# A change to a kernel

A Trainium2 kernel in raw Bass. Each change is traced through the code before it is run; then its result is given, and at the end why.

## The inputs

From the reference program:

~~~python
D_MODEL = 2048
BATCH = 1
SEQ = 256
DEPTH = 2
DEC_BATCH = 8
DEC_SEQ = 1
PAST_LEN = 2048
PAGE_SIZE = 128
N_A_LAYERS = DEPTH // 2
N_B_LAYERS = DEPTH - N_A_LAYERS
DN_HEAD_DIM = 128
DN_QK_HEADS = D_MODEL // 128
DN_V_HEADS = 2 * DN_QK_HEADS
DN_KEY_DIM = DN_QK_HEADS * DN_HEAD_DIM
DN_VAL_DIM = DN_V_HEADS * DN_HEAD_DIM
DN_CONV_DIM = 2 * DN_KEY_DIM + DN_VAL_DIM
DN_CONV_W = 4
DN_CHUNK = 64
DN_IN_DIM = DN_CONV_DIM + DN_VAL_DIM + 2 * DN_V_HEADS
SWA_HEAD_DIM = 64
SWA_HEADS = D_MODEL // SWA_HEAD_DIM
SWA_KV_HEADS = SWA_HEADS // 8
SWA_GROUP = SWA_HEADS // SWA_KV_HEADS
SWA_Q_DIM = SWA_HEADS * SWA_HEAD_DIM
SWA_KV_DIM = SWA_KV_HEADS * SWA_HEAD_DIM
WINDOW = 128
ATTN_SCALE = SWA_HEAD_DIM ** -0.5
REL_BUCKETS = 32
REL_MAX_DIST = 128
D_FF = -(-8 * D_MODEL // (3 * 256)) * 256
EPS = 1e-6
kernel_name = 'yoco_gated_deltanet_swa_sink_step'
_drawn_inputs = setup_inputs
def setup_inputs(seed: int = 0) -> dict:
    key = jax.random.key(seed)
    ks = jax.random.split(key, 24)
    def nrm(k, shape, scale):
        return jax.random.normal(k, shape, jnp.float32) * scale
    D = D_MODEL
    dt = jnp.exp(jax.random.uniform(ks[11], (N_A_LAYERS, DN_V_HEADS), jnp.float32,
                                    minval=math.log(1e-3), maxval=math.log(1e-1)))
    return {
        'x_prompt': nrm(ks[0], (BATCH, SEQ, D), 1.0),
        'x_sample': nrm(ks[1], (DEC_BATCH, DEC_SEQ, D), 1.0),
        'state_delta': nrm(ks[2], (N_A_LAYERS, DEC_BATCH, DN_V_HEADS, DN_HEAD_DIM, DN_HEAD_DIM), 0.05),
        'state_conv': nrm(ks[3], (N_A_LAYERS, DEC_BATCH, DN_CONV_W - 1, DN_CONV_DIM), 1.0),
        'cache_k_win': nrm(ks[4], (DEC_BATCH, WINDOW, SWA_KV_HEADS, SWA_HEAD_DIM), 1.0),
        'cache_v_win': nrm(ks[5], (DEC_BATCH, WINDOW, SWA_KV_HEADS, SWA_HEAD_DIM), 1.0),
        'norm_mix': 1.0 + nrm(ks[6], (DEPTH, D), 0.05),
        'norm_ffn': 1.0 + nrm(ks[7], (DEPTH, D), 0.05),
        'w_in_a': nrm(ks[8], (N_A_LAYERS, D, DN_IN_DIM), D ** -0.5),
        'conv_w_a': nrm(ks[9], (N_A_LAYERS, DN_CONV_W, DN_CONV_DIM), DN_CONV_W ** -0.5),
        'a_log': jnp.log(jax.random.uniform(ks[10], (N_A_LAYERS, DN_V_HEADS), jnp.float32, minval=1.0, maxval=16.0)),
        'dt_bias': dt + jnp.log(-jnp.expm1(-dt)),
        'gnorm_a': 1.0 + nrm(ks[12], (N_A_LAYERS, DN_HEAD_DIM), 0.05),
        'w_out_a': nrm(ks[13], (N_A_LAYERS, DN_VAL_DIM, D), DN_VAL_DIM ** -0.5),
        'norm_kv': 1.0 + nrm(ks[14], (D,), 0.05),
        'w_kv': nrm(ks[15], (D, 2 * SWA_KV_DIM), D ** -0.5),
        'w_q_b': nrm(ks[16], (N_B_LAYERS, D, SWA_Q_DIM), D ** -0.5),
        'w_o_b': nrm(ks[17], (N_B_LAYERS, SWA_Q_DIM, D), SWA_Q_DIM ** -0.5),
        'sinks': nrm(ks[18], (N_B_LAYERS, SWA_HEADS), 0.5),
        'rel_bias': nrm(ks[19], (REL_BUCKETS, SWA_HEADS), 0.5),
        'w_gate_up': nrm(ks[20], (DEPTH, D, 2 * D_FF), D ** -0.5),
        'w_down': nrm(ks[21], (DEPTH, D_FF, D), D_FF ** -0.5),
        'norm_final': 1.0 + nrm(ks[22], (D,), 0.05),
    }
def setup_inputs(seed=0):
    import zlib
    import numpy as np
    out = dict(_drawn_inputs(seed))
    spreads = {}
    factors = {'sinks': 6.522}
    for name, (base, spread) in spreads.items():
        noise = np.random.default_rng([zlib.crc32(name.encode()), seed]).standard_normal(out[name].shape)
        drawn = base * np.exp(spread * noise) if base else spread * noise
        out[name] = __import__('jax').numpy.asarray(drawn.astype(out[name].dtype))
    for name, factor in factors.items():
        out[name] = (out[name] * factor).astype(out[name].dtype)
    return out
~~~

## The kernel

This version passes the check below. Parts that the changes do not touch are left out, as marked.

~~~python
from contextlib import ExitStack
import concourse.bass as bass
import numpy as np
from concourse import mybir
ALU = mybir.AluOpType
ACT = mybir.ActivationFunctionType
AX = mybir.AxisListType
F32 = mybir.dt.float32
F32R = mybir.dt.float32r
ds = bass.ds
P = 128
HP = P // 2
QP = P // 4
EPS = 1e-6
CHUNK = 128
RAW = 4
ELEMS = 1024
# ... lines 18 to 36 stand in the diff
    c = np.concatenate([c, h], axis=1)
    dist = 2 * WINDOW - 1 - np.arange(3 * WINDOW)
    exact = BUCKETS // 2
    far = exact + (np.log(np.maximum(dist, exact).astype(np.float32) / exact)
                   / np.log(np.float32(WINDOW / exact)) * (BUCKETS - exact)).astype(np.int32)
    bucket = np.where(dist < exact, dist, np.minimum(far, BUCKETS - 1))
# ... lines 43 to 49 stand in the diff
              w_gate_up, w_down, norm_final, masks_in, buckets_in,
              y_prompt, y_sample, delta_p, conv_p, kwin_p, vwin_p, delta_s, conv_s, kwin_s, vwin_s):
    D = x_prompt.shape[2]
    NP = x_prompt.shape[1]
    NB = x_sample.shape[0]
    T = NP + NB
    KT = D // P
    VH = state_delta.shape[2]
# ... lines 58 to 63 left out
    HD = cache_k.shape[3]
# ... lines 65 to 96 left out
    with ctx:
        def sb(name, shape, dt=F32, stack=ctx):
            return stack.enter_context(nc.sbuf_tensor(name, shape, dt))
        def sem(name):
            return ctx.enter_context(nc.semaphore(name))
        lower = [ctx.enter_context(nc.psum_tensor(f"bank{i}", [P, 512], F32)) for i in range(4)]
        upper = ctx.enter_context(nc.psum_tensor("upper", [P, 4, 512], F32))
        bank = lower + [upper[:, i, :] for i in range(4)]
        B = bank[4:]
# ... lines 106 to 116 stand in the diff
        h_lo = sb("h_lo", [P, KT, T], F32R)
        w_raw = sb("w_raw", [P, RAW, ELEMS])
        w_hi = sb("w_hi", [P, SPL, ELEMS], F32R)
        w_lo = sb("w_lo", [P, SPL, ELEMS], F32R)
        rstd = sb("rstd", [P, T])
        norm_sq = sb("norm_sq", [P, 2, T])
        norm_h = sb("norm_h", [P, 2, T])
        dl = ExitStack()
        with dl:
# ... lines 126 to 133 left out
            tab_eb = sd("tab_eb", [P, VH, 3])
            gc_rows = sd("gc_rows", [VH, NP])
            setup = ExitStack()
            with setup:
# ... lines 138 to 140 left out
                ba = su("ba", [VH, 8, T])
# ... lines 142 to 144 left out
                gb_pad = su("gb_pad", [VH, 2, P])
# ... lines 146 to 158 left out
            with tail:
                def st_(name, shape, dt=F32):
                    return sb(name, shape, dt, tail)
# ... lines 162 to 165 left out
                qk = st_("qk", [P, 2, T])
# ... lines 167 to 174 left out
                Pa = st_("Pa", [P, 4, HP])
# ... lines 176 to 181 left out
                Xm = st_("Xm", [P, 4, HP])
# ... lines 183 to 186 left out
                S1 = st_("S1", [P, 2, P])
                S2 = st_("S2", [P, 2, P])
# ... lines 189 to 203 stand in the diff
                sc_b = st_("sc_b", [P, 4])
                sc_n = st_("sc_n", [P, 2])
                sc_e = st_("sc_e", [P, 4])
                sc_eg = st_("sc_eg", [P, 2, NB])
# ... lines 208 to 214 stand in the diff
            a_hi = sb("a_hi", [P, FT, T], F32R, low)
            a_lo = sb("a_lo", [P, FT, T], F32R, low)
            x_res = sb("x_res", [P, KT, T], F32, low)
            f_pair = sb("f_pair", [P, 4, T], F32, low)
            f_gate, f_h = f_pair[:, 0:2, :], f_pair[:, 2:4, :]
            f_sq = sb("f_sq", [P, 4, T], F32, low)
            part = sb("part", [P, 4, T], F32, low)
# ... lines 222 to 284 left out
        ba_dve = sem("ba_dve")
        tables_done = sem("tables_done")
# ... lines 287 to 323 left out
        qn_ready = sem("qn_ready")
        v_turned = sem("v_turned")
# ... lines 326 to 332 stand in the diff
        et_pre = sem("et_pre")
        et_exp = sem("et_exp")
# ... lines 335 to 343 left out
        seq_pe = sem("seq_pe")
        seq_act = sem("seq_act")
        seq_dve = sem("seq_dve")
        qdec_ready = sem("qdec_ready")
        prompt_state_stored = sem("prompt_state_stored")
        dec_padded = sem("dec_padded")
        dec_pe = sem("dec_pe")
        dec_act = sem("dec_act")
        dec_dve = sem("dec_dve")
        s_loaded = sem("decode_state_landed")
        s_stored = sem("decode_state_stored")
        outer_pe = sem("outer_pe")
        outer_dve = sem("outer_dve")
# ... lines 357 to 416 left out
        def bc(ap, dim, n):
            shape = list(ap.shape)
            return ap.unsqueeze(dim).broadcast_to(shape[:dim] + [n] + shape[dim:])
# ... lines 420 to 431 left out
        def tiles(pe, c, tl, part=None, cut=6, ends=None, own=False):
# ... lines 433 to 493 left out
        def root_act(act, k, bk=0):
            if k:
                nc.scalar.preload_act_table_set("natural_log_exp_and_others")
            nc.scalar.activation(rstd[:, :], bank[bk][:, 0:T], ACT.Ln, bias=bias_c[:, 0:1],
                                 scale=1.0 / D).then_inc(norm_ln, 1)
# ... lines 499 to 799 left out
        def pe_after_delta(pe):
# ... lines 801 to 1014 left out
            def turn_pair(i):
                for b in range(NBLK):
                    for t in range(2):
                        at = (2 * b + t) * P
# ... lines 1019 to 1078 left out
        def _(sp):
# ... lines 1080 to 1180 left out
            def bias_rows_in(g):
                after(sp, p_add, 8 * (g - 1))
                rows = bias_tiles[4 * g:4 * g + 4, :, :]
                src = bass.AP(rows.tensor, rows.offset + WINDOW - 1,
                              [[3 * WINDOW - 1, P], [P * 3 * WINDOW, 4], [1, 2 * WINDOW]])
                sp.dma_start(bias[:, g % 2, :, :], src).then_inc(bias_in, 16)
# ... lines 1187 to 1206 left out
        def _(pool):
            pool.memset(bias_c[:, 0:1], EPS).then_inc(consts_set, 1)
            pool.memset(bias_c[:, 1:2], EPS * EPS * P).then_inc(consts_set, 1)
            pool.memset(gb_pad[:, :, :], 0.0).then_inc(consts_set, 1)
            pool.dma_start(buckets[:, :], buckets_in).then_inc(at_in, 16)
# ... lines 1212 to 1218 stand in the diff
            pool.wait_ge(at_brow, 1)
            pool.dma_start(bias_rows, brow[:, :]).then_inc(at_bst, 16)
            def cached_rows(g):
                after(pool, silu_done, 2 * g)
                after(pool, dec_padded, 5 * g)
                pool.tensor_copy(cacc[:, :, NP:T], prevconv[:, ds(g, 1), :, :]).then_inc(pool_prev, 1)
            def stage(G):
                after(pool, outer_dve, 16 * G)
                pool.tensor_copy(sc_n[:, :], tab_neg[:, ds(2 * G, 2)]).then_inc(staged, 1)
                pool.tensor_copy(sc_eg[:, :, :], row_eg[:, ds(2 * G, 2), :]).then_inc(staged, 1)
                pool.tensor_copy(sc_eb[:, :, :], tab_eb[:, ds(2 * G, 2), :]).then_inc(staged, 1)
# ... lines 1230 to 1238 left out
            def first_inverse(G):
                pool.wait_ge(inv_dve, 15 * G + 1)
                pool.tensor_tensor(Um[:, 0:2, :], bc(ident_h, 1, 2), PaT[:, 0:2, :], ALU.subtract).then_inc(um_ready, 1)
                for b in range(2):
                    at, to = slice(HP * b, HP * (b + 1)), slice(HP * (1 - b), HP * (2 - b))
                    pool.wait_ge(um_ready, 3 * G + (1 + b))
                    pool.tensor_tensor(Um[to, 2:4, :], bc(ident_h[at, :], 1, 2), PaT[at, 2:4, :], ALU.subtract
                                       ).then_inc(um_ready, 1)
# ... lines 1247 to 1265 stand in the diff
                pool.wait_ge(ba_act, 7)
                pool.dma_start(gc_dram, gc_rows[:, :]).then_inc(gc_out, 16)
                pool.wait_ge(gc_out, 16)
# ... lines 1269 to 1275 stand in the diff
            def turn(g, G):
                for j in range(12):
                    if G is not None:
                        if j == 0:
                            stage(G)
                        elif j == 1:
# ... lines 1282 to 1289 stand in the diff
                            stage_gate(g)
                        elif j == 10:
# ... lines 1292 to 1299 left out
        def _(act):
            act.dma_start(ident, masks_in[:, 0:P]).then_inc(ident_in, 16)
# ... lines 1302 to 1314 left out
            for t in range(KT):
                act.wait_ge(x_turned, t + 2)
                nc.scalar.activation(x_first[:, t, 0:NP], bank[t % 4][:, 0:NP], ACT.Copy).then_inc(x_copied, 1)
# ... lines 1318 to 1331 left out
            nc.scalar.activation(ones_r[:, :], ones, ACT.Copy).then_inc(aux_copied, 1)
# ... lines 1333 to 1352 left out
            def write_gates(n):
# ... lines 1354 to 1367 left out
                elif n == 3:
# ... lines 1369 to 1374 left out
                    nc.scalar.activation(tab_neg[:, :], bank[7][:, VH:2 * VH], ACT.Exp).then_inc(ba_act, 1)
                else:
                    act.wait_ge(ba_pe, 4)
                    nc.scalar.activation(row_eg[:, :, :], bank[6][:, 0:VH * NB], ACT.Exp).then_inc(ba_act, 1)
                    at = VH * NB
                    nc.scalar.activation(tab_eb[:, :, 0], bank[6][:, at:at + VH], ACT.Exp).then_inc(ba_act, 1)
                    nc.scalar.activation(tab_eb[:, :, 1], bank[6][:, at + VH:at + 2 * VH], ACT.Copy).then_inc(ba_act, 1)
            def unit_copy(g, u, odd):
                first = isinstance(g, int) and g == 0 and u == 0
                act.wait_ge(w_used, 5 if first else 12 * g + (C_IN + 4 * (u + 1)))
# ... lines 1385 to 1406 left out
                for t in (2 * u, 2 * u + 1):
                    nc.scalar.activation(cacc[:, t, 0:NP], craw[:, t, 0:NP], ACT.Copy,
                                         scale=convw[:, ds(g, 1), t, 0]).then_inc(conv_tap, 1)
            def silu_qk(g, G):
                act.wait_ge(conv_out, 2 * g + 1)
                if G is not None:
# ... lines 1413 to 1419 stand in the diff
                after(act, qn_ready, g)
                nc.scalar.activation(k_sq[:, :], qk[:, 1, :], ACT.Square).then_inc(sq_ready, 1)
# ... lines 1422 to 1428 stand in the diff
                act.wait_ge(unit_copied, 3 * G + 3)
                nc.scalar.activation(zs[:, :, :], zs[:, :, :], ACT.Silu).then_inc(z_done, 1)
            def silu_v(g):
                act.wait_ge(conv_out, 2 * g + 2)
                nc.scalar.activation(vv, vv, ACT.Silu).then_inc(silu_done, 1)
                nc.scalar.preload_act_table_set("natural_log_exp_and_others")
            def early(g, n):
# ... lines 1436 to 1442 left out
                elif n == 22:
# ... lines 1444 to 1446 left out
                    nc.scalar.activation(k_sq[:, :], k_sq[:, :], ACT.Exp, scale=-0.5).then_inc(rn_ready, 1)
# ... lines 1448 to 1450 left out
            def step(G, n):
# ... lines 1452 to 1463 left out
                elif n == 5:
                    act.wait_ge(inv_pe, 12 * G + 2)
                    nc.scalar.activation(twos(Pa), pair23, ACT.Copy).then_inc(inv_act, 1)
# ... lines 1467 to 1471 left out
                elif n == 7:
                    act.wait_ge(inv_pe, 12 * G + 6)
                    nc.scalar.activation(twos(Um), pair23, ACT.Copy).then_inc(inv_act, 1)
                    for b in range(2):
                        at, to = slice(HP * b, HP * (b + 1)), slice(HP * (1 - b), HP * (2 - b))
                        m = nc.scalar.activation(Us[to, :, :], pair23[at, 1, :].rearrange("p (m n) -> p m n", m=2), ACT.Copy)
                    m.then_inc(inv_act, 1)
                elif n == 12:
                    act.wait_ge(inv_pe, 12 * G + 9)
                    for b in range(2):
                        at = slice(HP * b, HP * (b + 1))
                        m = nc.scalar.activation(UF[at, :, at], Um[at, :, :], ACT.Copy)
                    m.then_inc(inv_act, 1)
                elif n == 13:
                    act.wait_ge(inv_dve, 15 * G + 13)
                    nc.scalar.activation(Um[0:HP, 0:2, :], UF[HP:P, 0:2, HP:P], ACT.Copy).then_inc(inv_act, 1)
                    after(act, on_added, G)
                    nc.scalar.activation(q_sq[:, :], qk[:, 0, :], ACT.Square, scale=float(P * EPS ** 0.5)).then_inc(q_sq_ready, 1)
                elif n == 14:
                    act.wait_ge(inv_pe, 12 * G + 12)
                    for b in range(2):
                        m = nc.scalar.activation(UF[0:HP, 2 * b:2 * b + 2, HP:P],
                                                 B[0][HP * b:HP * (b + 1), 0:P].rearrange("p (m n) -> p m n", m=2),
                                                 ACT.Copy, scale=-1.0)
                    m.then_inc(inv_act, 1)
# ... lines 1497 to 1511 stand in the diff
                    act.wait_ge(on_ss, G + 1)
                    for i in range(2):
                        nc.scalar.activation(sqn[:, i, :], B[i][:, 0:T], ACT.Ln, bias=bias_c[:, 1:2],
                                             scale=1.0 / P).then_inc(on_ln, 1)
                    act.wait_ge(on_ln, 2 * G + 2)
                    nc.scalar.activation(sqn[:, :, :], sqn[:, :, :], ACT.Exp, scale=-0.5).then_inc(on_rn, 1)
# ... lines 1518 to 1586 left out
        def _(pe):
# ... lines 1588 to 1621 left out
            def write_gates(n):
                if n == 0:
                    pe.wait_ge(ba_dve, 7)
                    pe.wait_ge(prev_copied, 3)
                    for q_, src in ((0, 6), (1, 1)):
                        for c in range(2):
                            at = (2 * q_ + c) * VH
                            m = nc.tensor.transpose(bank[4][:, at:at + VH], ba[:, src, c * P:(c + 1) * P], ident[0:VH, 0:VH])
                    m.then_inc(ba_pe, 1)
                elif n == 1:
# ... lines 1632 to 1637 left out
                    nc.tensor.matmul(bank[7][:, 0:2 * VH], incl, tok_gb[:, 0, :, :], start=True, stop=True).then_inc(ba_pe, 1)
                else:
                    pe.wait_ge(ba_dve, 10)
                    nc.tensor.matmul(bank[6][:, 0:VH * NB], ones[0:VH, :], dexp[:, :, :], start=True, stop=True)
                    for q_ in range(2):
                        at = VH * NB + q_ * VH
# ... lines 1644 to 1647 left out
            def quarter(b, half_):
                at = HP * b + QP * half_
                return slice(at, at + QP)
            def each4(out, lhsT, rhs_):
                for i in range(2):
                    for b in range(2):
                        for m_ in (i, i + 2):
                            to = block(b if m_ < 2 else 1 - b)
                            mm = nc.tensor.matmul(out[to, m_ // 2, i * HP:(i + 1) * HP], lhsT(m_, b), rhs_(m_, b),
                                                  start=True, stop=True)
                return mm
            def half(t):
# ... lines 1660 to 1670 stand in the diff
                    pe.wait_ge(qn_ready, G + 1)
                    after(pe, outer_dve, 16 * G - 4)
                    for c in range(2):
                        m = nc.tensor.matmul(B[2][:, c * 2 * P:(c + 1) * 2 * P], qk[:, 1, c * P:(c + 1) * P],
                                             qk[:, :, c * P:(c + 1) * P], start=True, stop=True)
# ... lines 1676 to 1678 left out
                    for h in range(2):
                        for c in range(2):
                            at = (2 * h + c) * P
# ... lines 1682 to 1690 left out
                elif n == 4:
# ... lines 1692 to 1694 left out
                    each4(pair01, half(PaT), half(Pa)).then_inc(inv_pe, 1)
# ... lines 1696 to 1703 left out
                elif n == 6:
                    inv(inv_act, 2)
                    inv(inv_dve, 5)
                    each4(pair23, half(PaT), half(Pa)).then_inc(inv_pe, 1)
# ... lines 1708 to 1722 left out
                elif n == 11:
                    inv(inv_dve, 11)
                    for m_ in range(4):
                        for b in range(2):
                            lo, up = quarter(b, 1), quarter(b, 0)
# ... lines 1728 to 1730 left out
                elif n == 12:
                    inv(inv_dve, 12)
                    for m_ in range(4):
                        for b in range(2):
                            lo, up = quarter(b, 1), quarter(b, 0)
# ... lines 1736 to 1738 left out
                elif n == 13:
                    inv(inv_act, 7)
                    inv(inv_dve, 14)
                    for i in range(2):
                        for b in range(2):
                            m_ = 2 * b + i
# ... lines 1745 to 1747 left out
                elif n == 14:
                    inv(inv_act, 8)
                    inv(inv_dve, 15)
                    for i in range(2):
                        for b in range(2):
                            known = UF[block(1), 2 + i, block(1)] if b else Um[block(0), i, :]
                            m = nc.tensor.matmul(B[0][block(b), i * HP:(i + 1) * HP], Xm[block(b), i, :], known,
                                                 start=True, stop=True)
                    m.then_inc(inv_pe, 1)
                elif n == 15:
                    inv(inv_act, 9)
                    for h in range(2):
                        m = nc.tensor.matmul(B[1][:, h * P:(h + 1) * P], UF[:, 2 * h, :], vtok[:, h, 0, :],
# ... lines 1761 to 1769 stand in the diff
                    for h in range(2):
                        m = nc.tensor.matmul(B[2][:, h * NP:h * NP + P], vn[:, h, :], intraT[:, 2 * h, :],
                                             start=True, stop=True)
                    m.then_inc(seq_pe, 1)
                    pe.wait_ge(seq_dve, 7 * G + 2)
                    pe.wait_ge(k_copied, G + 1)
                    nc.tensor.matmul(B[3][:, 0:2 * P], ktok[:, 0, :], vn2[:, :, :], start=True,
# ... lines 1777 to 1790 stand in the diff
                elif n == 18:
                    pe.wait_ge(seq_dve, 7 * G + 4)
                    for h in range(2):
# ... lines 1794 to 1801 stand in the diff
                    for h in range(2):
                        out = B[2][:, h * NP + P:(h + 1) * NP]
                        nc.tensor.matmul(out, S1[:, h, :], qdec[:, h, :], start=True, stop=False)
                        m = nc.tensor.matmul(out, vn[:, h, :], intraT[:, 2 * h + 1, :], start=False, stop=True)
                    m.then_inc(seq_pe, 1)
# ... lines 1807 to 1830 stand in the diff
                    for i in range(2):
                        m = nc.tensor.matmul(B[i][:, 0:T], ones, sqn[:, i, :], start=True, stop=True)
                    m.then_inc(on_ss, 1)
            def early(g, G):
                pe.wait_ge(sq_ready, 3 * g + 3)
# ... lines 1836 to 1843 stand in the diff
            def turn(g, G):
                for j in range(12):
# ... lines 1846 to 1899 left out
        def _(dve):
            tt, ts, stt = nc.vector.tensor_tensor, nc.vector.tensor_scalar, nc.vector.scalar_tensor_tensor
# ... lines 1902 to 1930 left out
            def conv_state(n):
# ... lines 1932 to 1935 left out
                else:
# ... lines 1937 to 1939 left out
                    nc.vector.tensor_reduce(prevconv[:, :, 2:4, :], pc[:, 2 * KT:CT, :, :].rearrange(
                        "p (g t) b r -> p g t b r", t=2), AX.X, ALU.add).then_inc(prev_dve, 2)
            def write_gates(n):
                if n == 0:
                    dve.wait_ge(ba_act, 1)
                    ts(ba[:, 3, :], ba[:, 0, :], 1.0, None, ALU.add).then_inc(ba_dve, 1)
                    dve.wait_ge(ba_dve, 1)
                    nc.vector.reciprocal(ba[:, 1, :], ba[:, 3, :]).then_inc(ba_dve, 1)
                    dve.wait_ge(ba_act, 3)
                    ts(ba[:, 2, :], ba[:, 2, :], hcol[:, 1:2], None, ALU.add).then_inc(ba_dve, 1)
                    dve.wait_ge(ba_dve, 3)
                    ts(ba[:, 7, :], ba[:, 2, :], 0.0, None, ALU.max).then_inc(ba_dve, 1)
                    dve.wait_ge(ba_dve, 4)
                    stt(ba[:, 4, :], ba[:, 7, :], -2.0, ba[:, 2, :], ALU.mult, ALU.add).then_inc(ba_dve, 1)
                elif n == 1:
                    dve.wait_ge(ba_act, 5)
                    tt(ba[:, 0, :], ba[:, 7, :], ba[:, 5, :], ALU.add).then_inc(ba_dve, 1)
                    dve.wait_ge(ba_dve, 6)
                    ts(ba[:, 6, :], ba[:, 0, :], hcol[:, 2:3], -1.0, ALU.mult, ALU.mult).then_inc(ba_dve, 1)
                    dve.wait_ge(ba_dve, 7)
                    eye = ident[0:VH, 0:VH].unsqueeze(2).broadcast_to([VH, VH, NB])
# ... lines 1961 to 1972 stand in the diff
                    dve.wait_ge(conv_tap, 4 * g + (2 * u + k - 1))
# ... lines 1974 to 1977 left out
                n = T if j == 3 else NP
                stt(cacc[:, t, 0:n], craw[:, t, j:j + n], convw[:, ds(g, 1), t, j], cacc[:, t, 0:n], ALU.mult, ALU.add
                    ).then_inc(conv_out if k == 7 else conv_step, 1)
            def early(g, n):
                if 10 <= n < 14:
                    m_ = n - 10
# ... lines 1984 to 1997 left out
                elif n == 19:
                    dve.wait_ge(sq_ready, 3 * g + 2)
                    tt(k_hl[:, 1, :], k_sq[:, :], k_hl[:, 0, :].bitcast(F32), ALU.subtract).then_inc(sq_ready, 1)
                elif n == 22:
                    dve.wait_ge(rn_ready, g + 1)
                    tt(qk[:, 1, :], qk[:, 1, :], k_sq[:, :], ALU.mult).then_inc(qn_ready, 1)
# ... lines 2004 to 2019 left out
            def step(G, n):
# ... lines 2021 to 2023 left out
                h2 = lambda ap: ap.rearrange("p (h n) -> p h n", h=2)
# ... lines 2025 to 2042 left out
                elif 4 <= n <= 13 and n != 9:
# ... lines 2044 to 2059 left out
                    elif n == 6:
                        got(4)
                        tt(a2(Pb[:, :, :]), b2(pair23), m22(ident_h), ALU.add).then_inc(inv_dve, 1)
# ... lines 2063 to 2068 left out
                    elif n == 10:
                        got(8)
                        tt(twos(Um), twos(Um), pair01, ALU.subtract).then_inc(inv_dve, 1)
# ... lines 2072 to 2076 left out
                    elif n == 12:
                        got(10)
                        dve.wait_ge(inv_act, 9 * G + 7)
                        for b in range(2):
                            at = HP * b
# ... lines 2082 to 2084 left out
                        nc.vector.transpose(Tm[QP:HP, :, 0:QP], UF[0:QP, :, QP:HP]).then_inc(inv_dve, 1)
# ... lines 2086 to 2089 left out
                elif n in (15, 18):
# ... lines 2091 to 2093 left out
                    col = lambda s: s[:, c::2].unsqueeze(2).broadcast_to([P, 2, P])
                    tt(vn[:, :, :], h2(B[1 - c][:, 0:2 * P]), col(sc_b), ALU.mult).then_inc(seq_dve, 1)
# ... lines 2096 to 2129 stand in the diff
                        m = stt(S2[:, h, :], S1[:, h, :], egR[:, h, P - 1:P], B[3][:, h * P:(h + 1) * P],
# ... lines 2131 to 2143 stand in the diff
                        dve.wait_ge(q_sq_ready, G + 1)
                        tt(sqn[:, :, :], sqn[:, :, :], bc(q_sq[:, :], 1, 2), ALU.add).then_inc(on_added, 1)
# ... lines 2146 to 2428 left out
    masks, buckets = shape_constants()
# ... lines 2430 to 2445 left out
~~~

## The check

Each version is built for the chip and then run in the instruction-level simulator with its race detector on. The run must end, and the outputs must be finite and agree with the reference within bounds. A version can fail by a data race, a semaphore race, a deadlock, NaN or inf, wrong values, a read of memory that it has not written, or a refusal by the build. The simulator fills memory that was never written with NaN and refuses most reads of bytes that still belong to an earlier tile. The race detector takes semaphore waits and drains, with what follows from them, as order. Queue order serves between TensorE's matmuls and transposes, except in the row-tile case below; on another engine it does not order a compute instruction's write after an earlier compute instruction's read, whatever the distance. It also counts as data races, when nothing orders them, two engines on one PSUM bank and 32-partition quadrant, reads included; two matmuls from different row tiles of one tiling mode into one bank and quadrant; and two Pool instructions in which different Q7 cores both read or both write the same 16 partitions, the cores being counted from each operand's start partition. A wait on an engine's compute instruction covers its earlier compute instructions. Most reads of SBUF or PSUM bytes last written under another tensor's name are refused, padding included.

## Change 1, to the kernel above

~~~diff
--- before.py
+++ after.py
@@ -18,19 +18,17 @@
 WINDOW = 128
 BUCKETS = 32
 MASKED = -1e30
-NCONST = 5
+NCONST = 4
 NHALF = 4
 SEL = 8
+NSEL = 2 * SEL + 8
 def shape_constants():
     i = np.arange(P)
     row, col = i[:, None], i[None, :]
     up = row < col
     same = lambda m: row // m == col // m
     level = lambda m: same(2 * m) & ~same(m) & up
-    tile, b = row // 32, row % 8
-    here = (b % 4 == tile) & (row % 32 < 16)
-    gather = here & np.where(row % 32 < 8, (col < 96) & (col % 32 == b), col == 96 + b)
-    blocks = [row == col, row <= col, up, row >= 0, gather]
+    blocks = [row == col, row <= col, up, row >= 0]
     c = np.concatenate([b.astype(np.float32) * np.ones((P, P), np.float32) for b in blocks], axis=1)
     halves = [row == col, up & same(16), level(16).T, level(32)]
     h = np.concatenate([np.concatenate([b[0:64, 0:64], b[64:P, 64:P]]).astype(np.float32) for b in halves], axis=1)
@@ -43,7 +41,14 @@
     valid = (dist >= 0) & (dist < WINDOW)
     onehot = ((bucket[None, :] == np.arange(BUCKETS)[:, None]) & valid).astype(np.float32)
     floor = np.where(valid, 0.0, MASKED).astype(np.float32)[None, :] * np.ones((BUCKETS, 1), np.float32)
-    c = np.concatenate([c, (row % 32 == np.arange(SEL)[None, :]).astype(np.float32)], axis=1)
+    y = row % 32
+    part, r = np.where(y < SEL, y // 2, -1), y % 2
+    token = row // 32 + 4 * r == np.arange(SEL)[None, :]
+    first = [np.where(r == k, (part == 0) * 1.0 - (part == 1) + (part == 2), 0.0) for k in range(2)]
+    rest = [1.0 * ((r == k) & (part == 1)) for k in range(2)]
+    c = np.concatenate([c, token & (part == 0), token & (part == 3), *first, *rest,
+                        1.0 * ((part == 0) | (part == 1)) - (part == 2), part == 2, part == 3, part != 3
+                        ], axis=1).astype(np.float32)
     return np.ascontiguousarray(c), np.ascontiguousarray(np.concatenate([onehot, floor], axis=1))
 def yoco_step(nc, x_prompt, x_sample, state_delta, state_conv, cache_k, cache_v, norm_mix, norm_ffn,
               w_in, conv_w, a_log, dt_bias, gnorm, w_out, norm_kv, w_kv, w_q, w_o, sinks, rel_bias,
@@ -106,11 +111,14 @@
         pair01, pair23 = upper[:, 0:2, 0:P], upper[:, 2:4, 0:P]
         def twos(t):
             return t[:, :, :].rearrange("p (a m) n -> p a (m n)", a=2)
-        masks = sb("masks", [P, NCONST * P + NHALF * HP + SEL])
-        ident, incl, strict, ones, gather = (masks[:, i * P:(i + 1) * P] for i in range(NCONST))
+        masks = sb("masks", [P, NCONST * P + NHALF * HP + NSEL])
+        ident, incl, strict, ones = (masks[:, i * P:(i + 1) * P] for i in range(NCONST))
         ident_h, base_h, lvl16_h, lvl32_h = (
             masks[:, NCONST * P + i * HP:NCONST * P + (i + 1) * HP] for i in range(NHALF))
-        sel8 = masks[:, NCONST * P + NHALF * HP:NCONST * P + NHALF * HP + NB]
+        sel = masks[:, NCONST * P + NHALF * HP:]
+        key_sel, query_sel = sel[:, 0:NB], sel[:, NB:2 * NB]
+        k_first, k_rest = ([sel[:, 2 * NB + 2 * i + r:2 * NB + 2 * i + r + 1] for r in range(2)] for i in range(2))
+        d_first, d_rest, is_query, not_query = (sel[:, 2 * NB + 4 + i:2 * NB + 5 + i] for i in range(4))
         gains = sb("gains", [P, 6 * KT + 1])
         bias_c = sb("bias_c", [P, 2])
         h_hi = sb("h_hi", [P, KT, T], F32R)
@@ -189,15 +197,14 @@
                 s_dec = st_("s_dec", [P, 2, NB, P])
                 strow = st_("strow", [4 * (3 + NB), P])
                 crow = st_("crow", [P, 4, 3 + NB])
-                kmask = st_("kmask", [96, NB, P], F32R)
-                dec_dr = st_("dec_dr", [96, 2, P], F32R)
-                kq_diag = st_("kq_diag", [P, NB * 33])
-                kq_rows = st_("kq_rows", [P, 2, P])
+                kmask = st_("kmask", [P, 2, P], F32R)
+                dec_dr = st_("dec_dr", [P, 2, P], F32R)
+                kq_diag = st_("kq_diag", [P, 2 * (P + 1)])
                 q_sq = st_("q_sq", [P, T])
                 ones_r = st_("ones_r", [P, P], F32R)
                 floor = st_("floor", [P, P])
                 k_hl = st_("k_hl", [P, 2, T], F32R)
-                kv_pad = st_("kv_pad", [P, 3, 96])
+                kv_pad = st_("kv_pad", [P, 3, P])
                 dec_qk = st_("dec_qk", [P, NB])
                 dec_sel = st_("dec_sel", [P, 2, NB])
                 sc_g = st_("sc_g", [P, 4])
@@ -208,7 +215,6 @@
                 sc_eb = st_("sc_eb", [P, 2, 3])
                 sqn, oT, rhs, UF, Fm = norm_sq, norm_h, vn, NT, Xm
                 vv = cacc[:, 2:4, :]
-                dec_kd = Pa[0:96, 0:2, :].rearrange("p a n -> p (a n)").bitcast(F32R)
                 dec_d = Pb[:, :, :].rearrange("p (h a) n -> p h (a n)", h=2)
         low = ExitStack()
         with low:
@@ -326,7 +332,6 @@
         v_copied = sem("v_copied")
         k_turned = sem("k_turned")
         k_copied = sem("k_copied")
-        kmask_ready = sem("kmask_ready")
         gc_out = sem("gc_out")
         gc_landed = sem("gc_landed")
         gc_first = sem("gc_first")
@@ -1212,7 +1217,7 @@
             pool.dma_start(relb[:, :], rel_bias).then_inc(at_in, 16)
             pool.wait_ge(x_copied, KT + 1)
             pool.memset(craw[:, :, 0:3], 0.0).then_inc(pads_set, 1)
-            for t in (kq_diag[:, :], kv_pad[:, :, :], dec_qk[:, :]):
+            for t in (kq_diag[:, :], kv_pad[:, :, :]):
                 pool.memset(t, 0.0).then_inc(pads_set, 1)
             pool.wait_ge(norm_lo, KT // 2)
             pool.dma_start(x_spill, x_first[:, :, :].rearrange("p t n -> p (t n)")).then_inc(x_spilled, 16)
@@ -1247,19 +1252,19 @@
                 pool.wait_ge(um_ready, 3 * G + 3)
             def decode_pads(G):
                 pool.wait_ge(qn_ready, G + 1)
-                diag = kq_diag[:, :].rearrange("p (b c) -> p b c", c=33)
-                thrice = kv_pad[:, :, :].rearrange("p m (g c) -> p m g c", c=32)[:, :, :, 0:NB]
+                diag = kq_diag[:, :].rearrange("p (r x) -> p r x", r=2)[:, :, 0:P].rearrange("p r (c y) -> p r c y", c=4)
+                thrice = lambda m: kv_pad[:, m, :].rearrange("p (c y) -> p c y", c=4)[:, :, 0:6].rearrange(
+                    "p c (k r) -> p c k r", r=2)
+                rc = lambda t: t.rearrange("p (r c) -> p r c", r=2)
+                three = lambda t: t.rearrange("p (r c) -> p c r", r=2).unsqueeze(2).broadcast_to([P, 4, 3, 2])
                 k, q = qk[:, 1, NP:T], qk[:, 0, NP:T]
-                pool.tensor_tensor(diag[:, :, 0], k, ones[:, 0:NB], ALU.mult).then_inc(dec_padded, 1)
-                pool.tensor_copy(diag[:, :, NB], q).then_inc(dec_padded, 1)
-                pool.tensor_copy(thrice[:, 0, :, :], bc(k, 1, 3)).then_inc(dec_padded, 1)
+                pool.tensor_tensor(diag[:, :, :, 0:6:2], rc(k).unsqueeze(3).broadcast_to([P, 2, 4, 3]),
+                                   ones[:, 0:3 * NB].rearrange("p (r c k) -> p r c k", r=2, c=4), ALU.mult
+                                   ).then_inc(dec_padded, 1)
+                pool.tensor_copy(diag[:, :, :, 6], rc(q)).then_inc(dec_padded, 1)
+                pool.tensor_copy(thrice(0), three(k)).then_inc(dec_padded, 1)
                 for h in range(2):
-                    pool.tensor_copy(thrice[:, 1 + h, :, :], bc(vv[:, h, NP:T], 1, 3)).then_inc(dec_padded, 1)
-            def decode_keys(G):
-                pool.wait_ge(dec_dve, 11 * G + 2)
-                pool.tensor_tensor(kmask[:, :, :], bc(dec_kd.bitcast(F32), 1, NB),
-                                   sel8[0:96, :].unsqueeze(2).broadcast_to([96, NB, P]),
-                                   ALU.mult).then_inc(kmask_ready, 1)
+                    pool.tensor_copy(thrice(1 + h), three(vv[:, h, NP:T])).then_inc(dec_padded, 1)
             def first_turn():
                 pool.wait_ge(prev_dve, 4)
                 cached_rows(0)
@@ -1269,7 +1274,7 @@
                 pool.dma_start(gcb[:, :, :], gc_dram[0:2, :].unsqueeze(0).broadcast_to([P, 2, NP])).then_inc(gc_first, 16)
                 pool.wait_ge(x_spilled, 16)
                 pool.wait_ge(at_bst, 16)
-                pool.wait_ge(tables_done, 2)
+                pool.wait_ge(tables_done, 3)
                 stage_gate(0)
                 strict_beta(0)
                 pool.dma_start(conv_s[0, :, 0:2, :], state_conv[0, :, 1:3, :]).then_inc(stored, 16)
@@ -1282,8 +1287,6 @@
                             first_inverse(G)
                         elif j == 2:
                             decode_pads(G)
-                        elif j == 8:
-                            decode_keys(G)
                     if g is not None:
                         if j == 3:
                             cached_rows(g)
@@ -1413,7 +1416,7 @@
                     act.wait_ge(seq_pe, 7 * G + 4)
                     act.wait_ge(qdec_ready, G + 1)
                     act.wait_ge(dec_padded, 5 * G + 5)
-                    act.wait_ge(dec_pe, 4 * G + 1)
+                    act.wait_ge(dec_pe, 3 * G + 1)
                 nc.scalar.activation(qk[:, :, :], cacc[:, 0:2, :], ACT.Silu).then_inc(silu_done, 1)
             def square_qk(g):
                 act.wait_ge(silu_done, 2 * g + 1)
@@ -1422,7 +1425,7 @@
                 act.wait_ge(sq_ready, 3 * g + 1)
                 nc.scalar.activation(k_hl[:, 0, :], k_sq[:, :], ACT.Copy).then_inc(sq_ready, 1)
             def decode_out(G):
-                act.wait_ge(dec_pe, 4 * G + 4)
+                act.wait_ge(dec_pe, 3 * G + 3)
                 nc.scalar.activation(oT[:, :, NP:T], B[1][:, 0:2 * NB].rearrange("p (h b) -> p h b", h=2),
                                      ACT.Copy).then_inc(dec_act, 1)
             def silu_z(G):
@@ -1497,15 +1500,20 @@
                 elif n == 16:
                     act.wait_ge(seq_pe, 7 * G + 3)
                     nc.scalar.activation(S1[:, :, :], B[3][:, 0:2 * P], ACT.Copy).then_inc(seq_act, 1)
+                elif n == 17:
+                    act.wait_ge(dec_pe, 3 * G + 1)
+                    for r in range(2):
+                        m = nc.scalar.activation(kmask[:, r, :], B[0][:, 2 * P:3 * P], ACT.Copy, scale=k_first[r])
+                    m.then_inc(dec_act, 1)
                 elif n == 19:
-                    act.wait_ge(dec_dve, 11 * G + 7)
-                    nc.scalar.activation(dec_dr[:, :, :], dec_d[0:96, :, :], ACT.Copy).then_inc(dec_act, 1)
+                    act.wait_ge(dec_dve, 8 * G + 6)
+                    nc.scalar.activation(dec_dr[:, :, :], dec_d, ACT.Copy, scale=d_first).then_inc(dec_act, 1)
                     act.wait_ge(seq_pe, 7 * G + 6)
                     nc.scalar.activation(oT[:, :, 0:NP], B[2][:, :].rearrange("p (h n) -> p h n", h=2),
                                          ACT.Copy).then_inc(seq_act, 1)
                 elif n == 20:
                     act.wait_ge(seq_act, 2 * G + 2)
-                    act.wait_ge(dec_act, 2 * G + 2)
+                    act.wait_ge(dec_act, 3 * G + 3)
                     after(act, on_scaled, G)
                     nc.scalar.activation(sqn[:, :, :], oT[:, :, :], ACT.Square).then_inc(on_sq, 1)
                 elif n == 23:
@@ -1660,11 +1668,6 @@
                 return lambda m_, b: t[block(b), m_, :]
             def full(t):
                 return lambda m_, b: t[block(b), m_, block(b)]
-            def outer(i):
-                for bb in range(2):
-                    mm = nc.tensor.matmul(B[2 + i % 2][:, bb * 2 * P:(bb + 1) * 2 * P], kmask[:, 2 * i + bb, :],
-                                          dec_dr[:, :, :], start=True, stop=True)
-                return mm
             def step(G, n):
                 inv = lambda s, k: pe.wait_ge(s, (9 if s is inv_act else 15) * G + k)
                 if n == 1:
@@ -1761,9 +1764,9 @@
                                              start=True, stop=True)
                     m.then_inc(seq_pe, 1)
                     pe.wait_ge(dec_padded, 5 * G + 5)
-                    for i in range(3):
-                        nc.tensor.transpose(B[0][0:96, i * P:(i + 1) * P], kv_pad[:, i, :], ident)
-                    nc.tensor.matmul(B[0][0:96, 3 * P:3 * P + NB], kv_pad[:, 0, :], qk[:, 0, NP:T], start=True,
+                    for i, m_ in enumerate((1, 2, 0)):
+                        nc.tensor.transpose(B[0][:, i * P:(i + 1) * P], kv_pad[:, m_, :], ident)
+                    nc.tensor.matmul(B[0][:, 3 * P:3 * P + NB], kv_pad[:, 0, :], qk[:, 0, NP:T], start=True,
                                      stop=True).then_inc(dec_pe, 1)
                 elif n == 16:
                     pe.wait_ge(seq_dve, 7 * G + 1)
@@ -1777,14 +1780,14 @@
                                      stop=True).then_inc(seq_pe, 1)
                 elif n == 17:
                     pe.wait_ge(seq_act, 2 * G + 1)
-                    pe.wait_ge(dec_dve, 11 * G + 4)
+                    pe.wait_ge(dec_dve, 8 * G + 1)
                     nc.tensor.matmul(B[0][:, 0:2 * P], qk[:, 1, P:2 * P], S1[:, :, :], start=True,
                                      stop=True).then_inc(seq_pe, 1)
                     pe.wait_ge(s_loaded, 32 * G + 32)
                     for r in range(2):
                         for c in range(4):
-                            b = 4 * r + c
-                            m = nc.tensor.matmul(B[1][32 * c:32 * c + 32, 0:2 * P], kq_diag[:, 32 * b:32 * b + 32],
+                            b, at = 4 * r + c, P * r + 32 * c
+                            m = nc.tensor.matmul(B[1][32 * c:32 * c + 32, 0:2 * P], kq_diag[:, at:at + 32],
                                                  s_dec[:, :, b, :], start=(r == 0), stop=(r == 1),
                                                  tile_position=(0, 32 * c))
                     m.then_inc(dec_pe, 1)
@@ -1794,8 +1797,6 @@
                         m = nc.tensor.matmul(B[0][:, h * P:(h + 1) * P], UF[:, 2 * h + 1, :], rhs[:, h, :],
                                              start=True, stop=True)
                     m.then_inc(seq_pe, 1)
-                    pe.wait_ge(dec_dve, 11 * G + 5)
-                    nc.tensor.matmul(B[1][:, 0:2 * P], gather, kq_rows[:, :, :], start=True, stop=True).then_inc(dec_pe, 1)
                 elif n == 19:
                     pe.wait_ge(seq_dve, 7 * G + 5)
                     pe.wait_ge(qdec_ready, G + 1)
@@ -1807,24 +1808,25 @@
                     pe.wait_ge(seq_dve, 7 * G + 6)
                     nc.tensor.matmul(B[3][:, 0:2 * P], ktok[:, 1, :], vn2[:, :, :], start=True,
                                      stop=True).then_inc(seq_pe, 1)
-                    pe.wait_ge(dec_dve, 11 * G + 10)
+                    pe.wait_ge(dec_dve, 8 * G + 6)
                     for h in range(2):
                         m = nc.tensor.matmul(B[1][:, h * NB:(h + 1) * NB], dec_d[:, h, :], dec_sel[:, h, :],
                                              start=True, stop=True)
                     m.then_inc(dec_pe, 1)
                 elif n == 21:
-                    pe.wait_ge(kmask_ready, G + 1)
-                    pe.wait_ge(dec_dve, 11 * G + 11)
+                    pe.wait_ge(dec_dve, 8 * G + 8)
                     pe.wait_ge(seq_act, 2 * G + 2)
-                    outer(0).then_inc(outer_pe, 1)
+                    pe.wait_ge(dec_act, 3 * G + 3)
                     pe.wait_ge(seq_dve, 7 * G + 7)
-                    outer(1).then_inc(outer_pe, 1)
-                elif n == 22:
-                    pe.wait_ge(outer_dve, 16 * G + 4)
-                    outer(2).then_inc(outer_pe, 1)
+                    for r in range(2):
+                        for c in range(4):
+                            at = slice(32 * c, 32 * c + 32)
+                            m = nc.tensor.matmul(B[c][:, r * 2 * P:(r + 1) * 2 * P], kmask[at, r, :], dec_dr[at, :, :],
+                                                 start=True, stop=True, tile_position=(32 * c, 0))
+                            if r:
+                                m.then_inc(outer_pe, 1)
                 elif n == 23:
                     pe.wait_ge(outer_dve, 16 * G + 8)
-                    outer(3).then_inc(outer_pe, 1)
                     pe.wait_ge(on_sq, G + 1)
                     pe.wait_ge(rn_ln, min(G + 1, GROUPS - 1) + 1)
                     pe.wait_ge(on_added, G + 1)
@@ -1836,8 +1838,7 @@
                 if G is None:
                     pe.wait_ge(aux_copied, 3)
                 if G is not None:
-                    pe.wait_ge(dec_act, 2 * G + 2)
-                    pe.wait_ge(seq_dve, 7 * G + 5)
+                    pe.wait_ge(outer_dve, 16 * G + 4)
                 nc.tensor.matmul(B[0][:, 0:T], ones_r[:, :], k_hl[:, 0, :], start=True, stop=False)
                 nc.tensor.matmul(B[0][:, 0:T], ones_r[:, :], k_hl[:, 1, :], start=False, stop=True
                                  ).then_inc(ss_ready, 1)
@@ -1961,12 +1962,15 @@
                     tt(dexp[:, :, :], bc(ba[:, 6, NP:T], 1, VH), eye, ALU.mult).then_inc(ba_dve, 1)
                     dve.wait_ge(consts_set, 3)
                     for q_, src in ((0, 6), (1, 1)):
-                        nc.vector.tensor_copy(gb_pad[:, q_, :].rearrange("p (g c) -> p g c", c=32)[:, :, 0:NB],
-                                              bc(ba[:, src, NP:T], 1, 4)).then_inc(ba_dve, 1)
+                        nc.vector.tensor_copy(gb_pad[:, q_, :].rearrange("p (c y) -> p c y", c=4)[:, :, 0:NB].rearrange(
+                            "p c (k r) -> p c k r", r=2), ba[:, src, NP:T].rearrange("p (r c) -> p c r", r=2).unsqueeze(
+                            2).broadcast_to([VH, 4, 4, 2])).then_inc(ba_dve, 1)
                 else:
                     dve.wait_ge(ba_act, 13)
                     ts(tab_neg[:, :], tab_neg[:, :], -1.0, None, ALU.mult).then_inc(tables_done, 1)
                     stt(tab_eb[:, :, 2], tab_eb[:, :, 0], -1.0, tab_eb[:, :, 1], ALU.mult, ALU.mult).then_inc(tables_done, 1)
+                    dve.wait_ge(tables_done, 2)
+                    ts(tab_eb[:, :, 2], tab_eb[:, :, 2], not_query, is_query, ALU.mult, ALU.add).then_inc(tables_done, 1)
             def conv(g, u, k):
                 j, t = k // 2, 2 * u + k % 2
                 if j == 1:
@@ -2096,34 +2100,33 @@
                     dve.wait_ge(seq_dve, 7 * G + k)
                     tt(vn2[:, :, :], vn[:, :, :], col(sc_e), ALU.mult).then_inc(seq_dve, 1)
                     if n == 18:
-                        dve.wait_ge(dec_pe, 4 * G + 3)
-                        dve.wait_ge(dec_dve, 11 * G + 4)
-                        for h in range(2):
-                            stt(dec_d[0:96, h, :], B[1][0:96, h * P:(h + 1) * P], sc_eb[0:96, h, 2:3], dec_d[0:96, h, :],
-                                ALU.mult, ALU.add).then_inc(dec_dve, 1)
-                        nc.vector.tensor_copy(dec_d[96:P, :, :], h2(B[1][96:P, 0:2 * P])).then_inc(dec_dve, 1)
-                        for h in range(2):
-                            stt(dec_sel[:, h, :], ident[:, 96:96 + NB], sc_eb[:, h, 0:1], dec_qk[:, :], ALU.mult,
-                                ALU.add).then_inc(dec_dve, 1)
+                        dve.wait_ge(dec_act, 3 * G + 1)
+                        for r in range(2):
+                            m = stt(kmask[:, r, :], B[0][:, 2 * P:3 * P], k_rest[r], kmask[:, r, :].bitcast(F32),
+                                    ALU.mult, ALU.add)
+                        m.then_inc(dec_dve, 1)
                 elif n == 16:
-                    dve.wait_ge(dec_pe, 4 * G + 1)
-                    nc.vector.tensor_copy(dec_kd, B[0][0:96, 0:P]).then_inc(dec_dve, 1)
-                    dve.wait_ge(dec_dve, 11 * G + 1)
-                    tt(dec_kd[64:96], B[0][64:96, 0:P], dec_kd[64:96].bitcast(F32), ALU.subtract).then_inc(dec_dve, 1)
-                    tt(dec_d[0:96, :, :], h2(B[0][0:96, P:3 * P]), sc_eb[0:96, :, 1].unsqueeze(2).broadcast_to([96, 2, P]),
+                    dve.wait_ge(dec_pe, 3 * G + 1)
+                    tt(dec_d, h2(B[0][:, 0:2 * P]), sc_eb[:, :, 1].unsqueeze(2).broadcast_to([P, 2, P]),
                        ALU.mult).then_inc(dec_dve, 1)
-                    tt(dec_qk[0:96, :], B[0][0:96, 3 * P:3 * P + NB], ident[0:96, 0:NB], ALU.mult).then_inc(dec_dve, 1)
+                    tt(dec_qk[:, :], B[0][:, 3 * P:3 * P + NB], key_sel, ALU.mult).then_inc(dec_dve, 1)
                 elif n == 17:
                     dve.wait_ge(seq_pe, 7 * G + 4)
                     for h in range(2):
                         stt(rhs[:, h, :], B[0][:, h * P:(h + 1) * P], sc_n[:, h:h + 1], vtok[:, h, 1, :],
                             ALU.mult, ALU.add).then_inc(seq_dve, 1)
-                    dve.wait_ge(dec_pe, 4 * G + 2)
-                    nc.vector.tensor_copy(kq_rows[:, :, :], h2(B[1][:, 0:2 * P])).then_inc(dec_dve, 1)
+                    dve.wait_ge(dec_dve, 8 * G + 2)
+                    for h in range(2):
+                        stt(dec_sel[:, h, :], query_sel, sc_eb[:, h, 0:1], dec_qk[:, :], ALU.mult, ALU.add
+                            ).then_inc(dec_dve, 1)
+                    dve.wait_ge(dec_pe, 3 * G + 2)
+                    for h in range(2):
+                        stt(dec_d[:, h, :], B[1][:, h * P:(h + 1) * P], sc_eb[:, h, 2:3], dec_d[:, h, :],
+                            ALU.mult, ALU.add).then_inc(dec_dve, 1)
                 elif n == 19:
-                    dve.wait_ge(dec_act, 2 * G + 1)
-                    mid = dec_dr[32:64]
-                    tt(mid, dec_d[32:64, :, :], mid.bitcast(F32), ALU.subtract).then_inc(dec_dve, 1)
+                    dve.wait_ge(dec_act, 3 * G + 2)
+                    stt(dec_dr[:, :, :], dec_d, d_rest, dec_dr[:, :, :].bitcast(F32), ALU.mult, ALU.add
+                        ).then_inc(dec_dve, 1)
                     dve.wait_ge(seq_pe, 7 * G + 7)
                     after(dve, prompt_state_stored, 16 * G)
                     for h in range(2):
@@ -2131,13 +2134,12 @@
                                 ALU.mult, ALU.add)
                     m.then_inc(seq_dve, 1)
                 elif n in (21, 22, 23):
-                    for i in ((0, 1), (2,), (3,))[n - 21]:
-                        dve.wait_ge(outer_pe, 4 * G + (i + 1))
-                        for bb in range(2):
+                    for c in ((0, 1), (2,), (3,))[n - 21]:
+                        dve.wait_ge(outer_pe, 4 * G + (c + 1))
+                        for r in range(2):
                             for h in range(2):
-                                s = s_dec[:, h, 2 * i + bb, :]
-                                at = (2 * bb + h) * P
-                                stt(s, s, sc_eg[:, h, 2 * i + bb:2 * i + bb + 1], B[2 + i % 2][:, at:at + P],
+                                b, at = 4 * r + c, (2 * r + h) * P
+                                stt(s_dec[:, h, b, :], s_dec[:, h, b, :], sc_eg[:, h, b:b + 1], B[c][:, at:at + P],
                                     ALU.mult, ALU.add).then_inc(outer_dve, 1)
                     if n == 21:
                         dve.wait_ge(on_sq, G + 1)
~~~

### Trace

**Step 1. Hunks in order.**
- Constants: the gather block goes, and a 24-column `sel` area replaces 8 columns.
- Masks: `key_sel`, `query_sel`, `k_first`, `k_rest`, `d_first`, `d_rest`, `is_query`, `not_query`.
- Tiles: `kmask` [P,2,P], `dec_dr` [P,2,P], `kq_diag` 258 wide, `kv_pad` [P,3,P]. `kq_rows`, `dec_kd` and `kmask_ready` are removed.
- Pool: no memset of `dec_qk`, new `decode_pads`, no `decode_keys`, `tables_done` waited at 3.
- ACT: `dec_pe` is 3 per group. A new n==17 reads `B[0]` columns 256:384 into `kmask`. n==19 uses `scale=d_first`. `dec_act` is 3 per group.
- PE: transposes go to all 128 partitions, n==17 waits `dec_dve` 8G+1, the gather matmul goes, and outer products are row-tiled into `B[0..3]`. `early` waits `outer_dve` 16G+4.
- DVE: gate padding, a third `tables_done`, `dec_dve` of 8 per group, and a reordered state update.

**Step 2. Mask widths.** The added columns are 8 + 8 + 2 + 2 + 4 = 24, equal to `NSEL`. The slices take 0:8, 8:16, 16:20 and 20:24, in the order of the concatenation. For y = 0..5, `part` is 0,0,1,1,2,2, and y = 6,7 give part 3. The two key operations give hi for parts 0 and 2, and -hi + k for part 1. The two delta operations give hi for parts 0 and 1, and d - hi for part 2. The product is khi·dhi + klo·dhi + khi·dlo, which is the intended split.

**Step 3. `kq_diag`.** Element (r, c, y) sits at 129r + 32c + y. For r=0 keys land at 32c + 0,2,4 and the query at 32c + 6. For r=1, c=3 they land at 129 + 96 + y = 128 + 96 + (y+1), the odd slots. The PE slice `at = P*r + 32*c` picks exactly these, the last one 224:256 of 258. Other columns are zeroed by the memset. Each pattern has three free dims.

**Step 4. Is `dec_qk` read unwritten now that its memset is gone?** DVE n==16 writes `dec_qk[:, :]` on all 128 partitions from `B[0][:, 384:392]`, which the PE fills on all 128 partitions with the 128-column `kv_pad[:, 0, :]`. `kmask` and `dec_dr` are likewise written whole by ACT before DVE updates them. Nothing unwritten is read.

**Step 5. Counts for G=0.** `dec_pe`: n15 gives 1, n17 gives 2, n19 gives 3. `dec_act`: n17 1, n19 2, `decode_out` 3. `dec_dve`: n16 `dec_d` is 1 and `dec_qk` is 2; n17 `dec_sel` 3,4 and `dec_d` 5,6; n18 7; n19 8. The waits at 6 (PE n19, ACT n19) and 8 (PE n21) match. `tables_done` reaches 3, as the Pool waits.

**Step 6. Row-tiled outer products.** Row tile c writes only bank `B[c]`, for both r, so no two row tiles share a bank. Before them, `seq_act` 2 frees `B[2]`, `seq_dve` 7 frees `B[3]` and covers the earlier DVE reads of `B[0]`, and `dec_act` 3 frees `B[1]`. The `kmask` and `dec_dr` reads are covered by `dec_dve` 8. Afterwards `outer_dve` 4 frees `B[0]`, 8 frees `B[1]` and 12 frees `B[2]`; step 1 of the next group waits `16 * G - 4`, which is that 12.

**Step 7. Could `early` deadlock on `outer_dve` 16G+4?** It would if `early` were issued ahead of PE n==21. The body of PE `turn` is left out, so this stays undecided.

**Step 8. The two new readings of `B[0]` against PE n==17.** At n15 the PE writes four areas of bank `B[0]`: values at 0:256, keys at 256:384 and the dot products at 384:392. At n17 it writes `B[0][:, 0:2*P]` again, after
`pe.wait_ge(seq_act, 2 * G + 1)` and `pe.wait_ge(dec_dve, 8 * G + 1)`.

For G=0 the second wait is for 1. That is `tt(dec_d, h2(B[0][:, 0:2 * P]) ...)`. The next DVE instruction, `tt(dec_qk[:, :], B[0][:, 3 * P:3 * P + NB], key_sel ...)`, raises the count to 2 and still reads the same bank. Does some other PE wait cover it? PE n16 waits `seq_dve` 2, signalled in DVE n15, ahead of `dec_qk`. `seq_act` 1 is ACT n16, which waits only on `seq_pe` 3. Neither follows `dec_qk`. The old wait was 4 of 4, after the last of the n16 reads. The columns differ, 384:392 against 0:256, but the Trainium skill's page on PSUM states that a TensorE write and a VectorE access to one bank and quadrant collide even at disjoint columns.

**Step 9. ACT n==17.** It waits `dec_pe` 3G+1, met at PE n15, then runs
`nc.scalar.activation(kmask[:, r, :], B[0][:, 2 * P:3 * P], ACT.Copy, scale=k_first[r])` twice. It signals `dec_act` 1. Who waits for that? Only DVE n18 (`dec_act` 3G+1) and the later counts. PE n17 waits for ACT n16 at most, and ACT n17 does not wait for `seq_pe` 4. So the PE write into `B[0]` and two ACT reads of `B[0]` have no order in either direction. Both come after ACT n16, so an overlap in time is also possible. PE n18, `B[0][:, h * P:(h + 1) * P]`, waits only `seq_dve` 4, from DVE n17's `rhs`, and does not depend on `dec_act` either.

The stored key columns themselves survive, since `start=True` clears bits and not data. The trouble is the bank access, not the bytes.

**Step 10. DVE n18's read of `B[0]` 256:384.** It follows its wait for ACT. The next PE write to `B[0]` is n21, which waits `dec_dve` 8. That place is closed.

**Step 11. Weighing.** The values and counts hold together, and every printed operand looks legal. The fault met first should be in group 0 at n==17: the PE write to bank `B[0]` is unordered with ACT's `kmask` reads, and also with DVE's `dec_qk` read. Both stand on printed lines and need no particular schedule for the order to be missing. The possible deadlock of step 7 rests on unseen lines and ranks below. The forecast is a data race by PSUM bank conflict.

Verdict before the run: it fails with a data race (chance of passing: 5 in 100).

### Result

The version failed with a data race.

~~~text
PsumBankConflict: PSUM bank conflict (core 0): PE WRITE(upper) and the earlier DVE READ(upper) both use PSUM bank 4, partitions 0-31, and nothing orders them: the earlier instruction is DVE instruction #131 and engine PE is only synchronized with DVE instructions through #130.
Prior Instruction I-25426 : DVE TensorTensor out=[dt.float32@dec_qk_set:[[8, 128], [1, 8]]] in=[dt.float32@upper_set+384:[[2048, 128], [1, 8]], dt.float32@masks_set+768:[[792, 128], [1, 8]]] op=AluOpType.mult  update:S[dec_dve]++1
Current Instruction I-7158 :  PE Matmult wait:S[dec_dve]>=1 out=[dt.float32@upper_set:[[2048, 128], [1, 256]]] in=[dt.float32@S1_set:[[256, 128], [1, 256]], dt.float32@qk_set+392:[[528, 128], [1, 128]]] start_tensor_calc=True stop_tensor_calc=True tile_size=(128, 128) tile_position=(0, 0)  update:S[seq_pe]++1
~~~

## Trying a fix

Steps 8 and 9 found this: DVE #131 is the `dec_qk` product, which `wait:S[dec_dve]>=1` misses. `kmask` readings on ACT share bank 4 unordered with that write, and with DVE n==16. A repair must put all three before PE n==17. Waiting there for ACT n==17 could deadlock if `silu_qk`, which waits `seq_pe` `7 * G + 4`, comes first; so DVE takes the copies.

~~~diff
--- before.py
+++ after.py
@@ -1501,9 +1501,4 @@
                     act.wait_ge(seq_pe, 7 * G + 3)
                     nc.scalar.activation(S1[:, :, :], B[3][:, 0:2 * P], ACT.Copy).then_inc(seq_act, 1)
-                elif n == 17:
-                    act.wait_ge(dec_pe, 3 * G + 1)
-                    for r in range(2):
-                        m = nc.scalar.activation(kmask[:, r, :], B[0][:, 2 * P:3 * P], ACT.Copy, scale=k_first[r])
-                    m.then_inc(dec_act, 1)
                 elif n == 19:
                     act.wait_ge(dec_dve, 8 * G + 6)
@@ -1514,5 +1509,5 @@
                 elif n == 20:
                     act.wait_ge(seq_act, 2 * G + 2)
-                    act.wait_ge(dec_act, 3 * G + 3)
+                    act.wait_ge(dec_act, 2 * G + 2)
                     after(act, on_scaled, G)
                     nc.scalar.activation(sqn[:, :, :], oT[:, :, :], ACT.Square).then_inc(on_sq, 1)
@@ -1781,5 +1776,5 @@
                 elif n == 17:
                     pe.wait_ge(seq_act, 2 * G + 1)
-                    pe.wait_ge(dec_dve, 8 * G + 1)
+                    pe.wait_ge(dec_dve, 8 * G + 2)
                     nc.tensor.matmul(B[0][:, 0:2 * P], qk[:, 1, P:2 * P], S1[:, :, :], start=True,
                                      stop=True).then_inc(seq_pe, 1)
@@ -1817,5 +1812,5 @@
                     pe.wait_ge(dec_dve, 8 * G + 8)
                     pe.wait_ge(seq_act, 2 * G + 2)
-                    pe.wait_ge(dec_act, 3 * G + 3)
+                    pe.wait_ge(dec_act, 2 * G + 2)
                     pe.wait_ge(seq_dve, 7 * G + 7)
                     for r in range(2):
@@ -2101,5 +2096,5 @@
                     tt(vn2[:, :, :], vn[:, :, :], col(sc_e), ALU.mult).then_inc(seq_dve, 1)
                     if n == 18:
-                        dve.wait_ge(dec_act, 3 * G + 1)
+                        dve.wait_ge(dec_dve, 8 * G + 2)
                         for r in range(2):
                             m = stt(kmask[:, r, :], B[0][:, 2 * P:3 * P], k_rest[r], kmask[:, r, :].bitcast(F32),
@@ -2110,4 +2105,6 @@
                     tt(dec_d, h2(B[0][:, 0:2 * P]), sc_eb[:, :, 1].unsqueeze(2).broadcast_to([P, 2, P]),
                        ALU.mult).then_inc(dec_dve, 1)
+                    for r in range(2):
+                        ts(kmask[:, r, :], B[0][:, 2 * P:3 * P], k_first[r], None, ALU.mult)
                     tt(dec_qk[:, :], B[0][:, 3 * P:3 * P + NB], key_sel, ALU.mult).then_inc(dec_dve, 1)
                 elif n == 17:
@@ -2125,5 +2122,5 @@
                             ALU.mult, ALU.add).then_inc(dec_dve, 1)
                 elif n == 19:
-                    dve.wait_ge(dec_act, 3 * G + 2)
+                    dve.wait_ge(dec_act, 2 * G + 1)
                     stt(dec_dr[:, :, :], dec_d, d_rest, dec_dr[:, :, :].bitcast(F32), ALU.mult, ALU.add
                         ).then_inc(dec_dve, 1)
~~~

The two `kmask` copies stand before `dec_qk` on DVE, so the PE wait for `dec_dve` `8 * G + 2` covers every n==16 reading of `B[0]`, and ACT no longer reads that bank there. `dec_dve` keeps eight counts per group; `dec_act` falls to two, and its four waits follow. No new wait runs to another engine's later work. What remains is the place of `early` in the unseen `turn`, and a later fault hidden so far. Chance of passing: 77 in 100.

The patched version passed the check.

The passing run confirms that waiting for `dec_dve` `8 * G + 2` orders the `B[0]` readings; no chip run was made. The patch cures the fault and gives up the ACT share of the key split. "must put all three before" is false: ACT could read the surviving key columns after PE step 18, if it were also ordered with the DVE reads of that bank and before PE step 21. "its four waits follow": one moved to `dec_dve`. The `silu_qk` deadlock was a guess at left-out lines.

## Why change 1 failed

The deciding rule is in the Trainium skill's page on PSUM: two engines on one bank and quadrant collide, reads and disjoint columns included. Before the change PE waited `11 * G + 4`, past all four DVE step-16 increments, and ACT had no step 17. The page says the chip does not arbitrate, raises an error, and colliding readers mostly get wrong data, so a chip would be harmed when the accesses overlap.

The trace in hindsight. The forecast was right. Step 8 decided it: the wait for 1, the `dec_qk` read that makes 2, and the old wait of 4 of 4 all recount correctly.

One slip has no effect on the verdict: step 3 says that each pattern has three free dims, but the query copy into `diag[:, :, :, 6]` has two. Step 9's second fault, ACT reading `B[0]` for `kmask`, stands on the printed waits but is not named by the message; step 9 also leaves out that those reads had no order with the DVE step-16 reads of the bank. The patched version has neither pair.

Step 10 is thin: what puts the DVE step-18 read after PE step 18's write to `B[0]` is likely a wait in left-out lines, not the wait for ACT. Step 7 also rested on left-out lines; the patched version keeps the `outer_dve` wait of `early` and ends, so that doubt is settled for the checker.

To carry over. When a change renumbers or reorders increments on a counting semaphore, recount which instruction each wait reaches, and list every access by every engine of the same PSUM bank and quadrant, reads and disjoint columns too, and find what orders each two from different engines.
